# A change to a kernel

A Trainium2 kernel in Tile. Each change is traced through the code before it is run; then its result is given, and at the end why.

## The inputs

From the reference program:

~~~python
D_MODEL = 1024
BATCH = 1
SEQ = 512
DEPTH = 1
DEC_BATCH = 1
DEC_SEQ = 1024
PAST_LEN = 128
D_MIX = D_MODEL
D_ATTN = D_MIX // 2
D_POOL = D_MIX - D_ATTN
HEAD_DIM = 64
N_HEADS = D_ATTN // HEAD_DIM
N_KV_HEADS = 2
GROUP = N_HEADS // N_KV_HEADS
D_Q = N_HEADS * HEAD_DIM
D_KV = N_KV_HEADS * HEAD_DIM
POOL_WINDOWS = (2, 4, 8, 16)
N_POOL_GROUPS = len(POOL_WINDOWS)
POOL_GROUP_DIM = D_POOL // N_POOL_GROUPS
D_IN = D_Q + 2 * D_KV + D_POOL
D_FF = 4 * D_MODEL
GRID_W = 64
ROPE_THETA = 10000.0
Q_BLOCK = 128
EPS = 1e-6
N_MOD = 6
kernel_name = "hymba_attn_pool_encoder"
_first_inputs = setup_inputs
_drawn_inputs = setup_inputs
def setup_inputs(seed: int = 0) -> dict:
    key = jax.random.key(seed)
    ks = jax.random.split(key, 20)
    f32 = jnp.float32
    def nrm(k, shape, scale):
        return jax.random.normal(k, shape, f32) * scale
    def gain(k, shape):
        return 1.0 + 0.02 * jax.random.normal(k, shape, f32)
    return {
        "x_prompt": nrm(ks[0], (BATCH, SEQ, D_MODEL), 1.0),
        "x_sample": nrm(ks[1], (DEC_BATCH, DEC_SEQ, D_MODEL), 1.0),
        "c_prompt": nrm(ks[2], (BATCH, D_MODEL), 1.0),
        "c_sample": nrm(ks[3], (DEC_BATCH, D_MODEL), 1.0),
        "w_ada": nrm(ks[4], (DEPTH, D_MODEL, N_MOD * D_MODEL), 0.5 * D_MODEL ** -0.5),
        "b_ada": nrm(ks[5], (DEPTH, N_MOD * D_MODEL), 0.01),
        "g_pre_mix": gain(ks[6], (DEPTH, D_MODEL)),
        "g_post_mix": gain(ks[7], (DEPTH, D_MODEL)),
        "g_pre_mlp": gain(ks[8], (DEPTH, D_MODEL)),
        "g_post_mlp": gain(ks[9], (DEPTH, D_MODEL)),
        "w_in": nrm(ks[10], (DEPTH, D_MODEL, D_IN), D_MODEL ** -0.5),
        "g_q": gain(ks[11], (DEPTH, HEAD_DIM)),
        "g_k": gain(ks[12], (DEPTH, HEAD_DIM)),
        "w_pool": nrm(ks[13], (DEPTH, N_POOL_GROUPS, POOL_GROUP_DIM, POOL_GROUP_DIM), POOL_GROUP_DIM ** -0.5),
        "pool_scale": gain(ks[14], (DEPTH, D_POOL)),
        "w_out": nrm(ks[15], (DEPTH, D_MIX, D_MODEL), D_MIX ** -0.5),
        "w_ff1": nrm(ks[16], (DEPTH, D_MODEL, D_FF), D_MODEL ** -0.5),
        "w_ff2": nrm(ks[17], (DEPTH, D_FF, D_MODEL), D_FF ** -0.5),
    }
def setup_inputs(seed=0):
    import zlib
    import numpy as np
    out = dict(_first_inputs(seed))
    spreads = {}
    factors = {'b_ada': 3.901,
     'g_pre_mix': 8.0,
     'g_post_mix': 23.143,
     'g_pre_mlp': 98.729,
     'g_post_mlp': 105.773,
     'g_q': 118.64,
     'g_k': 121.396,
     'pool_scale': 68.161}
    for name, (base, spread) in spreads.items():
        noise = np.random.default_rng([zlib.crc32(name.encode()), seed]).standard_normal(out[name].shape)
        drawn = base * np.exp(spread * noise) if base else spread * noise
        out[name] = __import__('jax').numpy.asarray(drawn.astype(out[name].dtype))
    for name, factor in factors.items():
        out[name] = (out[name] * factor).astype(out[name].dtype)
    return out
def setup_inputs(seed=0):
    import zlib
    import numpy as np
    out = dict(_drawn_inputs(seed))
    spreads = {}
    factors = {'g_pre_mlp': 2.675, 'g_post_mlp': 2.771, 'g_q': 8.0, 'g_k': 8.0}
    for name, (base, spread) in spreads.items():
        noise = np.random.default_rng([zlib.crc32(name.encode()), seed]).standard_normal(out[name].shape)
        drawn = base * np.exp(spread * noise) if base else spread * noise
        out[name] = __import__('jax').numpy.asarray(drawn.astype(out[name].dtype))
    for name, factor in factors.items():
        out[name] = (out[name] * factor).astype(out[name].dtype)
    return out
~~~

## The kernel

This version passes the check below. Parts that the changes do not touch are left out, as marked.

~~~python
from contextlib import ExitStack
import concourse.bass as bass
import concourse.tile as tile
from concourse import mybir
from concourse._compat import with_exitstack
F32 = mybir.dt.float32
F32R = mybir.dt.float32r
I32 = mybir.dt.int32
BF16 = mybir.dt.bfloat16
AF = mybir.ActivationFunctionType
AL = mybir.AluOpType
AX = mybir.AxisListType
PSUM = bass.MemoryType.PSUM
KB = 8
NFB = 32
EPS = 1e-6
MAGIC = float(0x5F3759DF)
V_GPM, V_GQM, V_GPL, V_GQL, V_PS, V_B, V_C = 0, 8, 16, 24, 32, 36, 84
NV = 100
def weave(fg, bgs):
    credit = [0.0] * len(bgs)
    for _ in fg:
        for i, (bg, rate) in enumerate(bgs):
            credit[i] += rate
            while credit[i] >= 1.0:
                credit[i] -= 1.0
                next(bg, None)
def drain(g):
    for _ in g:
        pass
def chain(*gs):
    for g in gs:
        yield from g
@with_exitstack
def hymba_encoder_layer(ctx, tc, xp, xs, ns_, vec, gqk, rope, edge, ident_in, w_ada_c,
                        w_in_k, w_in, w_pool, w_out, w_ff1, w_ff2, yp, ys):
    nc = tc.nc
    T = {0: 512, 1: 1024}
    NH = {0: 1, 1: 2}
    X = {0: xp, 1: xs}
    Y = {0: yp, 1: ys}
    def open_pool(name, bufs=1, **kw):
        g = tc.tile_pool(name=name, bufs=bufs, reuse_waits="tile", **kw)
        p = g.__enter__()
        return p, (lambda: g.__exit__(None, None, None))
    def open_each(prefix, n, **kw):
        ps = [open_pool(f"{prefix}{i}", **kw) for i in range(n)]
        def close():
            for _, c in reversed(ps):
                c()
        return [p for p, _ in ps], close
    const = ctx.enter_context(tc.tile_pool(name="const", bufs=1))
    rpool = ctx.enter_context(tc.tile_pool(name="rpool", bufs=2))
    st_p = ctx.enter_context(tc.tile_pool(name="stats", bufs=2))
    dram = ctx.enter_context(tc.tile_pool(name="dram", bufs=1, space=bass.MemoryType.DRAM))
    ps_mm = ctx.enter_context(tc.tile_pool(name="ps_mm", bufs=2, space=PSUM))
    ps_m = ctx.enter_context(tc.tile_pool(name="ps_m", bufs=1, space=PSUM))
# ... lines 58 to 60 left out
    q_d = {c: dram.tile([4, 64, 2, 2, T[c]], F32, name=f"q_d{c}") for c in (0, 1)}
    a_d = {c: dram.tile([4, 2, 2, 64, T[c]], F32, name=f"a_d{c}") for c in (0, 1)}
    p_d = {c: dram.tile([4, 128, T[c]], F32, name=f"p_d{c}") for c in (0, 1)}
    u_d = dram.tile([4, 128, 1024], F32, name="u_d")
    f_d = dram.tile([7, 14, 128, 512], F32, name="f_d")
    fl_d = dram.tile([2, 4, 128, 512], F32, name="fl_d")
    s1_d = dram.tile([16, 128, 512], F32, name="s1_d")
    x1_d = {c: dram.tile([8, 128, T[c]], F32, name=f"x1_d{c}") for c in (0, 1)}
    dma = nc.sync.dma_start
    put = nc.scalar.dma_start
    vt = const.tile([128, NV], F32, name="vt")
    dma(vt, vec)
    ident = const.tile([128, 128], F32, name="ident")
    dma(ident, ident_in)
    ones = const.tile([128, 128], F32, name="ones")
    nc.vector.memset(ones, 1.0)
    mod = const.tile([128, 48, 2], F32, name="mod")
    a_mix = const.tile([128, KB, 2], F32, name="a_mix")
    a_mlp = const.tile([128, KB, 2], F32, name="a_mlp")
    gg_mix = const.tile([128, KB, 2], F32, name="gg_mix")
    gg_mlp = const.tile([128, KB, 2], F32, name="gg_mlp")
    edge_t = const.tile([128, 4, 2, 8], F32, name="edge_t")
    wp = const.tile([128, 4, 128], F32, name="wp")
    def bvec(off, n):
        return vt[:, off:off + n].unsqueeze(2).to_broadcast([128, n, 2])
    sc = const.tile([128, 2, KB], F32, name="sc")
# ... lines 87 to 91 left out
    def load_raw(src, n=1024):
        r = rpool.tile([128, 1024], F32, tag="raw", name="raw")
        dma(r[:, :n], src)
        return r
    wp_ = [None]
    def load_w(src, n=1024, dst=None):
        r = load_raw(src, n)
        if dst is None:
            fh, fl = (wp_[0].tile([128, 1024], F32R, tag=t, name=t)[:, :n] for t in ("wh", "wl"))
        else:
            fh, fl = dst()
        nc.scalar.activation(out=fh, in_=r[:, :n], func=AF.Copy)
        nc.vector.tensor_tensor(fl, r[:, :n], fh.bitcast(F32), AL.subtract)
        return tuple(f.rearrange("p (k m) -> p k m", m=128) for f in (fh, fl))
    w_seq = []
    w_ready = []
    AHEAD = 2
    def next_w():
        while w_seq and len(w_ready) < AHEAD + 1:
            w_ready.append(load_w(*w_seq.pop(0)))
        return w_ready.pop(0)
    def mm_tile():
        return ps_mm.tile([128, 512], F32, tag="mm", name="mm")
    def block(ps, wh, wl, acts, ks=range(KB)):
        for i, k in enumerate(ks):
            ah, al = acts[k]
            nc.tensor.matmul(ps, lhsT=wh[:, k, :], rhs=ah, start=(i == 0), stop=False)
            nc.tensor.matmul(ps, lhsT=wh[:, k, :], rhs=al, start=False, stop=False)
            nc.tensor.matmul(ps, lhsT=wl[:, k, :], rhs=ah, start=False, stop=(i == len(ks) - 1))
            if i % 2 or i == len(ks) - 1:
                yield
    def rsqrt_small(out, ms, shape, pool, tag):
        t = pool.tile(shape, F32, tag=tag + "t", name="rs_t")
        nc.vector.tensor_scalar(out.bitcast(I32), ms.bitcast(I32), -0.5, MAGIC, op0=AL.mult, op1=AL.add)
        for _ in range(3):
            nc.vector.tensor_tensor(t, out, out, AL.mult)
            nc.vector.scalar_tensor_tensor(t, t, -0.5, ms, op0=AL.mult, op1=AL.mult)
            nc.vector.scalar_tensor_tensor(out, t, 1.5, out, op0=AL.add, op1=AL.mult)
    def norm_bc(ms, n=4, keep=False):
        rs = st_p.tile([128, n], F32, tag="nv_rs", name="nv_rs")
        rsqrt_small(rs, ms, [128, n], st_p, "nv")
        r = ps_m.tile([128, n * 128], F32, tag="m", name="nv_r")
        for j in range(n):
            nc.tensor.matmul(r[:, j * 128:(j + 1) * 128], lhsT=rs[:, j:j + 1].to_broadcast([128, 128]),
                             rhs=ident, start=True, stop=True)
        if keep:
            return r
        rt = st_p.tile([128, n * 128], F32, tag="nv_R", name="nv_R")
        nc.scalar.activation(out=rt, in_=r, func=AF.Copy)
        return rt
    def square_sums(m, sq, first, last):
        n = m.shape[1]
        for j in range(n):
            nc.tensor.matmul(m[:, j:j + 1], lhsT=sq[:, j * 128:(j + 1) * 128], rhs=ones[:, 0:1],
                             start=first and j == 0, stop=last and j == n - 1)
    def sums_tile(n=4):
        return ps_m.tile([128, 512], F32, tag="m", name="nv_m")[:, 0:n]
    def norm_sums(m, keep=False):
        n = m.shape[1]
        ms = st_p.tile([128, n], F32, tag="nv_ms", name="nv_ms")
        nc.vector.tensor_scalar(ms, m, 1.0 / 1024.0, EPS, op0=AL.mult, op1=AL.add)
        return norm_bc(ms, n, keep)
    def norm_vec(sqs, keep=False):
        m = sums_tile(sqs[0].shape[1] // 128)
        for i, sq in enumerate(sqs):
            square_sums(m, sq, i == 0, i == len(sqs) - 1)
        return norm_sums(m, keep)
    def sumsq_add(ss, src, m, eng):
        sq = ss if m == 0 else st_p.tile([128, 512], F32, tag="sq", name="sq")[:, :src.shape[-1]]
        nc.scalar.activation(out=sq, in_=src, func=AF.Square)
        if 0 < m < KB - 1:
            eng.tensor_tensor(ss, ss, sq, AL.add)
        return sq
    def modulate(xt, R, a, sh, hh, hl, pin=False, eng=None):
        (eng or nc.vector).tensor_tensor(xt, xt, R, AL.mult)
        ins = nc.scalar.activation(out=xt, in_=xt, func=AF.Identity, bias=sh, scale=a)
        if pin:
            tc.keep_in_program_order(ins)
        nc.scalar.activation(out=hh, in_=xt, func=AF.Copy)
        nc.vector.tensor_tensor(hl, xt, hh.bitcast(F32), AL.subtract)
    def gemv_part(c, jb, r, cb, out):
        return nc.vector.tensor_tensor_reduce(out=out, in0=r, in1=cb, op0=AL.mult, op1=AL.add,
                                              scale=1.0, scalar=0.0, accum_out=mod[:, jb, c:c + 1])
    def mod_mix(c, k):
        mc = mod[:, k:k + 9:8, c]
        nc.vector.tensor_tensor(mc, mc, vt[:, V_B + k:V_B + k + 9:8], AL.add)
        nc.vector.scalar_tensor_tensor(a_mix[:, k, c:c + 1], mod[:, 8 + k, c:c + 1], 1.0,
                                       vt[:, V_GPM + k:V_GPM + k + 1], op0=AL.add, op1=AL.mult)
    def gemv_done(c, j0):
        mc = mod[:, j0:j0 + 8, c]
        nc.vector.tensor_tensor(mc, mc, vt[:, V_B + j0:V_B + j0 + 8], AL.add)
        if j0 == 16:
            nc.vector.tensor_tensor(gg_mix[:, :, c], mc, vt[:, V_GQM:V_GQM + 8], AL.mult)
        if j0 == 32:
            nc.vector.scalar_tensor_tensor(a_mlp[:, :, c], mc, 1.0, vt[:, V_GPL:V_GPL + 8],
                                           op0=AL.add, op1=AL.mult)
        if j0 == 40:
            nc.vector.tensor_tensor(gg_mlp[:, :, c], mc, vt[:, V_GQL:V_GQL + 8], AL.mult)
    def gemv_cols(c, cb, lo=16, hi=48, pool=None):
        late = []
        for jb in range(lo, hi):
# ... lines 193 to 197 left out
            else:
                r = pool.tile([128, 1024], F32, tag="g", name="g", bufs=2)
# ... lines 200 to 208 left out
    def make_cb(c, cb, pool=None, tag="m"):
        for hf in range(2):
            m = (pool or ps_m).tile([128, 512], F32, tag=tag, name="cbm")
            for k in range(4):
                kb = hf * 4 + k
                nc.tensor.matmul(m[:, k * 128:(k + 1) * 128],
                                 lhsT=sc[:, c, kb:kb + 1].to_broadcast([128, 128]), rhs=ident,
                                 start=True, stop=True)
            nc.scalar.activation(out=cb[:, hf * 512:(hf + 1) * 512], in_=m, func=AF.Copy)
    attc, attc_close = open_pool("attc", side="right")
    inp, inp_close = open_pool("inp", side="right")
    attp, attp_close = open_pool("attp", side="right")
    pq, pq_close = open_pool("pq", side="right")
    pd, pd_close = open_pool("pd", side="right")
    pc, pc_close = open_each("pc", 3, side="right")
    pa, pa_close = open_pool("pa")
    pb, pb_close = open_each("pb", KB)
    ac = {0: attp, 1: attc}
    vst = {c: ac[c].tile([128, T[c] // 128, 2, 2, 64], F32R, name=f"vst{c}") for c in (1, 0)}
    kst = {c: ac[c].tile([128, 2, T[c]], F32, name=f"kst{c}") for c in (1, 0)}
    cb0 = inp.tile([128, 1024], F32, name="cb0")
    tabs = inp.tile([128, 4, 8, 64], F32, name="tabs")
    def tmp(name, tag):
        return inp.tile([128, 512], F32, tag=tag, name=name, bufs=2)
    def setup_rest():
        dma(edge_t, edge)
        dma(wp.rearrange("p g d -> p (g d)"), w_pool)
        gt = tmp("gt", "y")
        dma(gt[:, 0:128], gqk.partition_broadcast(128))
        nc.vector.tensor_scalar(gt[:, 0:64], gt[:, 0:64], 0.125, None, op0=AL.mult)
        cst = tmp("cs", "t2")
        dma(cst, rope)
        cs = cst.rearrange("p (a b d) -> p a b d", a=2, b=8)
        def gb(lo):
            return gt[:, lo:lo + 32].unsqueeze(1).to_broadcast([128, 8, 32])
        yield
        for qk in range(2):
            o = 64 * qk
            nc.vector.tensor_tensor(tabs[:, 2 * qk, :, 0:32], cs[:, 0], gb(o), AL.mult)
            nc.vector.tensor_tensor(tabs[:, 2 * qk, :, 32:64], cs[:, 0], gb(o + 32), AL.mult)
            nc.vector.scalar_tensor_tensor(tabs[:, 2 * qk + 1, :, 0:32], cs[:, 1], -1.0, gb(o + 32),
                                           op0=AL.mult, op1=AL.mult)
            nc.vector.tensor_tensor(tabs[:, 2 * qk + 1, :, 32:64], cs[:, 1], gb(o), AL.mult)
            yield
    R_t = {}
    h_t = {}
    n_post = [0]
    s2 = ps_s.tile([128, 1024], F32, tag="s", name="s2")
    def pre_norm(hf):
        ms = st_p.tile([128, 4], F32, tag="pn_ms", name="pn_ms")
        for j in range(4):
            x = raw_tile()
            dma(x, ns_[hf * 4 + j])
            nc.scalar.activation(out=x, in_=x, func=AF.Square, accum_out=ms[:, j:j + 1])
            yield
        nc.vector.tensor_scalar(ms, ms, 1.0 / 1024.0, EPS, op0=AL.mult, op1=AL.add)
        R_t[1, hf] = norm_bc(ms)
        yield
    def raw_tile():
        return rpool.tile([128, 1024], F32, tag="raw", name="raw")
    def make_h(c, hf, pool):
        R = R_t[c, hf]
        xs2 = []
        def load():
            k = 2 * len(xs2)
            x2 = inp.tile([128, 1024], F32, tag="g", name="g", bufs=2) if hf and k < 4 else raw_tile()
            x2 = x2.rearrange("p (k t) -> p k t", k=2)
            dma(x2, X[c][k:k + 2, :, hf * 512:(hf + 1) * 512].rearrange("k p t -> p k t"))
            xs2.append(x2)
        if hf:
            load()
            load()
        for k in range(KB):
            if hf == 0:
                mod_mix(c, k)
            hh = pool[k].tile([128, 512], F32R, name=f"hh{hf}_{k}")
            hl = pool[k].tile([128, 512], F32R, name=f"hl{hf}_{k}")
            if k // 2 == len(xs2):
                load()
            x2 = xs2[k // 2]
            modulate(x2[:, k % 2], R, a_mix[:, k, c:c + 1], mod[:, k, c:c + 1], hh, hl,
                     eng=nc.vector)
            h_t[c, hf, k] = (hh, hl)
            yield
    def evac(ps, t=None):
        t = inp.tile([128, 528], F32, tag="pl", name="xT", bufs=3)[:, :512] if t is None else t
        nc.scalar.activation(out=t, in_=ps, func=AF.Copy)
        return t
    def natural(xT, pool=None, tag="t", out=None):
        t = (pool or ps_t).tile([128, 512], F32, tag=tag, name="nat") if out is None else out
        for j in range(4):
            nc.tensor.transpose(t[:, j * 128:(j + 1) * 128], xT[:, j * 128:(j + 1) * 128], ident)
        return t
    def qk_post(c, hf, xT, blk):
        is_q = blk < 4
        n_post[0] += 1
        t = natural(xT, ps_m, "m") if n_post[0] % 2 else natural(xT, out=s2[:, 512:1024])
        yield
        sq = st_p.tile([128, 512], F32, tag="sq", name="sqh")
        nc.scalar.activation(out=sq, in_=t, func=AF.Square)
        ms = st_p.tile([128, 8], F32, tag="qms", name="qms")
        nc.vector.tensor_reduce(ms, sq.rearrange("p (g d) -> p g d", d=64), AX.X, AL.add)
        nc.vector.tensor_scalar(ms, ms, 1.0 / 64.0, EPS, op0=AL.mult, op1=AL.add)
        rs = st_p.tile([128, 8], F32, tag="qrs", name="qrs")
        rsqrt_small(rs, ms, [128, 8], st_p, "q")
        yield
        y = tmp("y", "y")
        nc.vector.tensor_tensor(y.rearrange("p (g d) -> p g d", d=64), t.rearrange("p (g d) -> p g d", d=64),
                                rs.unsqueeze(2).to_broadcast([128, 8, 64]), AL.mult)
        b0 = hf * 4
        tC = tabs[:, 0 if is_q else 2, b0:b0 + 4, :].unsqueeze(2).to_broadcast([128, 4, 2, 64])
        tS = tabs[:, 1 if is_q else 3, b0:b0 + 4, :].unsqueeze(2).to_broadcast([128, 4, 2, 64])
        t2 = tmp("t2", "t2")
        y4, b4 = (z.rearrange("p (j h d) -> p j h d", j=4, h=2) for z in (y, t2))
        nc.vector.tensor_tensor(b4[:, :, :, 0:32], y4[:, :, :, 32:64], tS[:, :, :, 0:32], AL.mult)
        nc.vector.tensor_tensor(b4[:, :, :, 32:64], y4[:, :, :, 0:32], tS[:, :, :, 32:64], AL.mult)
        nc.vector.tensor_tensor(y4, y4, tC, AL.mult)
        nc.vector.tensor_tensor(y, y, t2, AL.add)
        yield
        tt = natural(y)
        hl = inp.tile([128, 2, 512], F32R, tag="rh", name="rh", bufs=2)
        nc.scalar.activation(out=hl[:, 0], in_=tt, func=AF.Copy)
        nc.vector.tensor_tensor(hl[:, 1], tt, hl[:, 0].bitcast(F32), AL.subtract)
        sl = slice(hf * 512, (hf + 1) * 512)
        if is_q:
            for h in range(2):
                put(q_d[c][blk, :, h, :, sl], hl[h * 64:h * 64 + 64].bitcast(F32))
        else:
            for p in range(2):
                for h in range(2):
                    put(kst[c][p * 64:p * 64 + 64, h, sl], hl[h * 64:h * 64 + 64, p].bitcast(F32))
        yield
    def v_post(c, hf, xT):
        t = natural(xT)
        tv = t.rearrange("p (j h d) -> p j h d", j=4, h=2)
        vh = vst[c][:, hf * 4:hf * 4 + 4, :, 0, :]
        vl = vst[c][:, hf * 4:hf * 4 + 4, :, 1, :]
        nc.scalar.activation(out=vh, in_=tv, func=AF.Copy)
        nc.vector.tensor_tensor(vl, tv, vh.bitcast(F32), AL.subtract)
        yield
    u_t = {}
    def u_evac(ps, g):
        u = pq.tile([128, 8 + 512 + 8], F32, name=f"up{g}")
        nc.gpsimd.memset(u[:, 0:8], 0.0)
        nc.gpsimd.memset(u[:, 520:528], 0.0)
        u_t[g] = u
        nc.scalar.activation(out=u[:, 8:520], in_=ps, func=AF.Copy)
    def u_load(g, f, u):
        lo, hi = (8, 528) if f == 0 else (0, 520)
        e = 0 if f == 0 else 520
        nc.gpsimd.memset(u[:, e:e + 8], 0.0)
        dma(u[:, lo:hi], u_d[g, :, f * 512 + lo - 8:f * 512 + hi - 8])
    def u_post(c, g, buf=None):
        w = 2 << g
        hw = w // 2
        for f in range(NH[c]):
            if c:
                u, nx = buf
                u_load(g, f, u)
                yield
            else:
                u = u_t[g]
                nx = inp.tile([128, 528], F32, tag="pl", name="pl", bufs=3)
            cur, off, width, step = u, 8 - hw, 512 + w - 1, 1
            for lv in range(g + 1):
                width -= step
                nc.vector.tensor_tensor(nx[:, :width], cur[:, off:off + width],
                                        cur[:, off + step:off + step + width], AL.add)
                cur, off = nx, 0
                step *= 2
                yield
            mx = u[:, 8:520]
            ends = []
            if f == 0:
                ends.append((0, hw, 0))
            if f == NH[c] - 1 and hw > 1:
                ends.append((513 - hw, 512, 1))
            for lo, hi, e in ends:
                nc.vector.tensor_tensor(cur[:, lo:hi], cur[:, lo:hi], edge_t[:, g, e, 0:hi - lo], AL.mult)
            nc.vector.scalar_tensor_tensor(mx, cur[:, :512], 1.0 / w, mx, op0=AL.mult, op1=AL.subtract)
            yield
            pp = ps_t.tile([128, 512], F32, tag="t", name="pp")
            nc.tensor.matmul(pp, lhsT=wp[:, g, :], rhs=mx, start=True, stop=True)
            nc.scalar.activation(out=mx, in_=pp, func=AF.Copy, scale=vt[:, V_PS + g:V_PS + g + 1])
            put(p_d[c][g, :, f * 512:f * 512 + 512], mx)
            yield
    STRIPES = (4, 5, 0, 1, 2, 3, 6, 7, 8, 9)
    def in_proj_p():
        make_cb(0, cb0, ps_t, "t")
        make_cb(1, cb1, ps_t, "t")
        pss = [mm_tile() for _ in range(2)]
        pss += [ps_t.tile([128, 512], F32, tag="t", name="tb") for _ in range(2)]
        pss += [s2[:, 0:512], s2[:, 512:1024], ps_x.tile([128, 512], F32, tag="x", name="xb")]
        hp = []
        ss = st_p.tile([128, 512], F32, tag="ss", name="ss")
        for k in range(KB):
            t = pd.tile([128, 512], F32, name=f"hp{k}")
            dma(t, xp[k])
            hp.append(t)
        for k in range(KB):
            if k == 0:
                nc.scalar.activation(out=ss, in_=hp[k], func=AF.Square)
            else:
                sq = st_p.tile([128, 512], F32, tag="sq", name="sq")
                nc.scalar.activation(out=sq, in_=hp[k], func=AF.Square)
                nc.vector.tensor_tensor(ss, ss, sq, AL.add)
        R = norm_vec([ss])
        late = []
        def sample_part(lag):
            while len(late) > lag:
                jb, r = late.pop(0)
                tc.keep_in_program_order(gemv_part(1, jb, r, cb1, r))
        for k in range(KB):
            for jb in (k, 8 + k):
                r = pa.tile([128, 1024], F32, tag="ga", name="ga", bufs=7)
                dma(r, w_ada_c[jb])
                junk = inp.tile([128, 528], F32, tag="pl", name="junk", bufs=3)[:, :512].bitcast(BF16)
                ins = gemv_part(0, jb, r, cb0, junk)
                if k:
                    tc.keep_in_program_order(ins)
                late.append((jb, r))
            w = pb[k].tile([128, 7, 128], F32, name=f"pw{k}")
            dma(w.rearrange("p b m -> p (b m)"), w_in_k[k])
            mod_mix(0, k)
            nc.vector.tensor_tensor(hp[k], hp[k], R, AL.mult)
            nc.scalar.activation(out=hp[k], in_=hp[k], func=AF.Identity, bias=mod[:, k, 0:1], scale=a_mix[:, k, 0:1])
            sample_part(4)
            for i in range(7):
                nc.tensor.matmul(pss[i], lhsT=w[:, i, :], rhs=hp[k], start=(k == 0), stop=(k == KB - 1))
                yield
        xs_ = {}
        for i in (2, 3, 0, 4, 5, 1):
            xs_[STRIPES[i]] = evac(pss[i], pq.tile([128, 512], F32, name=f"xp{i}"))
        u_evac(pss[6], 0)
        sample_part(0)
        yield
        posts.append(qk_post(0, 0, xs_[4], 4))
        posts.append(qk_post(0, 0, xs_[0], 0))
        posts.append(v_post(0, 0, xs_[5]))
        posts.append(u_post(0, 0))
        rp = run_posts()
        for g in range(1, 4):
            w = pc[3 - g].tile([128, 8, 128], F32, name=f"pu{g}")
            dma(w, w_in[6 + g].rearrange("p k m -> p (k m)"))
            ps = mm_tile()
            for k in range(KB):
                nc.tensor.matmul(ps, lhsT=w[:, k, :], rhs=hp[k], start=(k == 0), stop=(k == KB - 1))
                if k % 2:
                    next(rp, None)
                yield
            u_evac(ps, g)
            posts.append(u_post(0, g))
        for b in (1, 2, 3):
            posts.append(qk_post(0, 0, xs_[b], b))
        rest.append(rp)
    S_IN = (4, 5, 9, 0, 8, 1, 7, 2, 6, 3)
    def in_proj_s():
        pend = []
        ws = {}
        for blk, hf in [(b, f) for f in range(2) for b in S_IN[:3]] + [(b, f) for b in S_IN[3:] for f in range(2)]:
            if hf == 0:
                ws[blk] = next_w()
            wh, wl = ws[blk]
            ps = mm_tile()
            for _ in block(ps, wh, wl, [h_t[1, hf, k] for k in range(KB)]):
                if pend and next(pend[0], 1) == 1:
                    pend.pop(0)
                yield
            if blk < 5:
                pend.append(qk_post(1, hf, evac(ps), blk))
            elif blk == 5:
                pend.append(v_post(1, hf, evac(ps)))
            else:
                put(u_d[blk - 6, :, hf * 512:(hf + 1) * 512], evac(ps))
        while pend:
            if next(pend[0], 1) == 1:
                pend.pop(0)
            yield
    def attention(c, pool):
        n = T[c]
        nkb = n // 128
        ns = n // 512
        units = [(qb, j) for j in range(4) for qb in range(nkb)]
        state = {}
        def qk(u, h):
            qb, j = units[u]
            kv = j // 2
            if h == 0:
                qc = 1
                if qb % qc == 0:
                    q2 = pool.tile([128, 2, 2, qc * 128], F32, tag="q", name="q", bufs=2)
                    for dup in range(2):
                        dma(q2[dup * 64:dup * 64 + 64],
                                            q_d[c][j, :, :, :, qb * 128:(qb + qc) * 128])
                    state["q"] = q2
                q = state["q"][:, :, :, qb % qc * 128:qb % qc * 128 + 128].bitcast(F32R)
                ph = pool.tile([128, nkb, 2, 128], F32R, tag="ph", name="ph", bufs=2)
                pl = pool.tile([128, nkb, 2, 128], F32R, tag="pl", name="pl", bufs=2)
                state[u] = {"q": q, "ph": ph, "pl": pl}
            q = state[u]["q"]
            s = ps_s.tile([128, 1024], F32, tag="s", name="s") if c else s2
            for f in range(ns):
                for p in range(2):
                    nc.tensor.matmul(s[:, f * 512:(f + 1) * 512], lhsT=q[:, h, p, :],
                                     rhs=kst[c][:, kv, f * 512:(f + 1) * 512].bitcast(F32R),
                                     start=(p == 0), stop=(p == 1))
            mx = st_p.tile([128, 1], F32, tag="amx", name="amx", bufs=3)
            den = st_p.tile([128, 1], F32, tag="aden", name="aden", bufs=3)
            nc.vector.tensor_reduce(mx, s[:, :n], AX.X, AL.max, negate=True)
            pr = pool.tile([128, n], F32, tag="p", name="p", bufs=3)
            nc.scalar.activation(out=pr, in_=s[:, :n], func=AF.Exp, bias=mx, accum_out=den)
            nc.vector.reciprocal(den, den)
            if h == 0:
                nc.scalar.activation(out=pr, in_=pr, func=AF.Copy, scale=den)
            else:
                nc.vector.tensor_scalar(pr, pr, den, None, op0=AL.mult)
            state[u][h] = pr
        def tr(u, h, f):
            pr = state[u][h]
            t = ps_t.tile([128, 4, 128], F32, tag="t", name="pT")
            for k in range(4):
                nc.tensor.transpose(t[:, k, :], pr[:, (4 * f + k) * 128:(4 * f + k + 1) * 128], ident)
            hi = state[u]["ph"][:, 4 * f:4 * f + 4, h, :]
            lo = state[u]["pl"][:, 4 * f:4 * f + 4, h, :]
            nc.scalar.activation(out=hi, in_=t, func=AF.Copy)
            nc.vector.tensor_tensor(lo, t, hi.bitcast(F32), AL.subtract)
        def pv(u):
            qb, j = units[u]
            kv = j // 2
            st = state.pop(u)
            x = ps_x.tile([128, 2, 128], F32, tag="x", name="x")
            for k in range(nkb):
                v = vst[c][:, k, kv].rearrange("p a d -> p (a d)")
                nc.tensor.matmul(x, lhsT=v, rhs=st["ph"][:, k], start=(k == 0), stop=False)
                nc.tensor.matmul(x, lhsT=v, rhs=st["pl"][:, k], start=False, stop=(k == nkb - 1))
                if k % 4 == 3:
                    yield
            ao = pool.tile([128, 2, 128], F32, tag="ao", name="ao", bufs=2)
            nc.scalar.activation(out=ao, in_=x, func=AF.Copy)
            put(a_d[c][j].rearrange("h p d t -> (p d) h t")[:, :, qb * 128:(qb + 1) * 128], ao)
        nu = len(units)
        for i in range(2 * nu + 3):
            if i < 2 * nu:
                qk(i // 2, i % 2)
                yield
            if 1 <= i <= 2 * nu:
                for f in range(ns):
                    tr((i - 1) // 2, (i - 1) % 2, f)
                    yield
            if i >= 3 and i % 2 == 1:
                yield from pv((i - 3) // 2)
    ss_t = {}
    acc = {}
    hb = {}
    ring = [[], 0]
    land_ = [None, 0]
    def land():
        return land_[0].tile([128, 512], F32, tag="x", name="x", bufs=land_[1])
    def pair():
        pools, n = ring
        ring[1] += 1
        n %= sum(b for _, b in pools)
        for i, (pool, b) in enumerate(pools):
            if n < b:
                return tuple(pool.tile([128, 512], F32R, tag=f"f{t}{i}", name=f"f{t}", bufs=b) for t in "hl")
            n -= b
    def hi_lo(c, hf):
        return [(t[:, 0], t[:, 1]) for t in hb[c, hf]]
    acts_ = {}
    def out_prep(c, hf, pool, n, lands=None):
        sl = slice(hf * 512, (hf + 1) * 512)
        acts = acts_[c, hf] = {}
        def landing():
            return lands.pop(0) if lands else pool.tile([128, 512], F32, tag="l", name="l", bufs=4)
        for k in (4, 5, 6, 7, 0, 1, 2, 3):
            r = landing()
            if k < 4:
                r2 = landing()
                for p, z in enumerate((r, r2)):
                    for h in range(2):
                        dma(z[h * 64:h * 64 + 64], a_d[c][k, h, p, :, sl])
                nc.vector.tensor_tensor(r, r, r2, AL.add)
            else:
                dma(r, p_d[c][k - 4, :, sl])
            hh, hl = (pool.tile([128, 512], F32R, tag=f"o{t}", name=f"o{t}", bufs=n) for t in "hl")
            nc.scalar.activation(out=hh, in_=r, func=AF.Copy)
            nc.vector.tensor_tensor(hl, r, hh.bitcast(F32), AL.subtract)
            acts[k] = (hh, hl)
            yield
    def out_proj(c, hf):
        acts = acts_.pop((c, hf))
        yield
        ss = st_p.tile([128, 512], F32, tag="ss", name="ss")
        for m in range(KB):
            wh, wl = next_w()
            ps = mm_tile()
            yield from block(ps, wh, wl, acts, ks=(4, 5, 6, 7, 0, 1, 2, 3))
            nc.scalar.activation(out=acc[c, hf][m], in_=ps, func=AF.Copy)
            sq = sumsq_add(ss, acc[c, hf][m], m, nc.vector)
        ss_t[c, hf] = ss, sq
    def out_post(c, hf):
        sl = slice(hf * 512, (hf + 1) * 512)
        R = norm_vec(ss_t[c, hf])
        yield
        sqs = []
        if c == 0:
            sums = sums_tile()
        else:
            ss = st_p.tile([128, 512], F32, tag="ss", name="ss2")
        for m in range(KB):
            mx = acc[c, hf][m]
            xt = land()
            dma(xt, X[c][m, :, sl])
            nc.vector.scalar_tensor_tensor(mx, mx, gg_mix[:, m, c:c + 1], R, op0=AL.mult, op1=AL.mult)
            nc.vector.tensor_tensor(mx, mx, xt, AL.add)
            put(x1_d[c][m, :, sl], mx)
            if c == 0:
                nc.scalar.activation(out=xt, in_=mx, func=AF.Square)
                sqs.append(xt)
                if m > 1:
                    square_sums(sums, sqs[m - 2], m == 2, False)
            else:
                sq = sumsq_add(ss, mx, m, nc.vector)
            yield
        if c == 0:
            for m in (KB - 2, KB - 1):
                square_sums(sums, sqs[m], False, m == KB - 1)
            R2 = norm_sums(sums)
        else:
            R2 = norm_vec([ss, sq])
        yield
        if c == 1 and hf == 1:
            yield from combine_h(R2)
            return
        for m, (hh, hl) in enumerate(hi_lo(c, hf)):
            modulate(acc[c, hf][m], R2, a_mlp[:, m, c:c + 1], mod[:, 24 + m, c:c + 1], hh, hl)
            yield
    def ffn_ops(groups):
        ops = []
        g0 = done = 0
        for gi, G in enumerate(groups):
            first, last = gi == 0, gi == len(groups) - 1
            while done < min(g0 + G + 1, NFB):
                ops.append(((w_ff1[done],), done, None))
                done += 1
            for m in range(KB):
                ops.append(((w_ff2[m, :, g0:g0 + G, :], G * 128), None, (m, g0, G, first, last)))
            g0 += G
        return ops
    def sumsq_last(c, hf, m, t0, n, fin):
        a = acc[c, hf][m][:, t0:t0 + n]
        if m == 0 and t0 == 0:
            ss_t[c, hf] = st_p.tile([128, 512], F32, tag="ss", name="ssf")
        ss = ss_t[c, hf][:, t0:t0 + n]
        sq = sumsq_add(ss, a, m, nc.vector)
        if m == KB - 1:
            fin((c, hf, [ss, sq], t0, n))
    def ffn(c, ops, fin):
        f_t = {}
# ... lines 668 to 690 left out
    SGROUPS = ((0, 5), (10, 5), (20, 4))
    LAST0 = 28
    PAIRS = [(g0 + i, g0 + G + i) for g0, G in SGROUPS for i in range(G)] + [(28, 30), (29, 31)]
    NE = 12
    hop = {}
    stage_ = [None]
    def stage():
        return stage_[0].tile([128, 512], F32, tag="x", name="x", bufs=12)
    def prod(ps, w, b, start=True):
        wh, wl = w
        n = len(b)
        for k, (bh, bl) in enumerate(b):
            for i, (x, y) in enumerate(((wh, bh), (wh, bl), (wl, bh))):
                nc.tensor.matmul(ps, lhsT=x[:, k, :], rhs=y, start=start and k == i == 0,
                                 stop=k == n - 1 and i == 2, skip_group_check=not start)
            if k % 2 or k == n - 1:
                yield
    def split(hi, lo, x):
        nc.scalar.activation(out=hi, in_=x, func=AF.Copy)
        nc.vector.tensor_tensor(lo, x, hi.bitcast(F32), AL.subtract)
    made = set()
    def combine_h(R2):
        a0, a1 = acc[1, 0], acc[1, 1]
        def put_op(p, k, x):
            t = hop[p][k]
            split(t[:, 0], t[:, 1], x)
# ... lines 717 to 745 left out
        for k in range(4):
            hop[P4].append(eb[k].tile([128, 2, 512], F32R, tag="a", name="hT"))
# ... lines 748 to 750 left out
    def hops(p):
        return [(t[:, 0], t[:, 1]) for t in hop[p]]
    def w_pair(x, n=1024):
        h, l = (wp_[0].tile([128, 1024], F32R, tag=t, name=t)[:, :n] for t in ("wh", "wl"))
        split(h, l, x)
        return tuple(f.rearrange("p (k m) -> p k m", m=128) for f in (h, l))
    def w_two(x):
        w = w_pair(x)
        return [tuple(f[:, 4 * i:4 * i + 4] for f in w) for i in range(2)]
    def ff1_s(need, ahead):
        seq = [(e, True, False) for e in range(NE)] + [(i, False, i < NE) for i in range(len(PAIRS))]
        n_raw = [0]
        def raw(i, q, early):
            if early:
                t = raw_tile()
            else:
                r = n_raw[0] % 6
                n_raw[0] += 1
                t = raw_tile() if r < 2 else ed[r - 2].tile([128, 1024], F32, tag="a", name="rawx")
            dma(t, w_ff1[PAIRS[i][q]])
            return t
        raws = []
        def load_raws(upto):
            while len(raws) <= min(upto, len(seq) - 1):
                i, early, late = seq[len(raws)]
                raws.append([raw(i, q, early) for q in range(1 if early else 2)])
# ... lines 777 to 802 left out
        for n in range(len(order) - 1):
            if order[n][1] == P4 and order[n + 1][1] in (P1, P5):
                order[n], order[n + 1] = order[n + 1], order[n]
        order[-5:] = [order[n] for n in (-4, -5, -2, -3, -1)]
        count = [0]
        def prepare(upto):
            while gens and count[0] < upto:
                i, g = gens[0]
                got = next(g, None)
                if got is None:
                    gens.pop(0)
                    continue
                ready[i, got[0]] = got[1]
                count[0] += 1
        bank = {}
        s = {}
        f = {}
        def square(x, src):
            nc.scalar.activation(out=x, in_=src, func=AF.Relu)
            nc.scalar.activation(out=x, in_=x, func=AF.Square)
        for n, (i, p, early, late) in enumerate(order):
# ... lines 824 to 829 left out
            if p == P1 or (p == P6 and late):
                bank[i, "a"] = ps_f.tile([128, 512], F32, tag="a", name="pa", bufs=3)
            if p == P5:
                bank[i, "c"] = ps_f.tile([128, 512], F32, tag="c", name="pc", bufs=2)
                if late:
                    s["l", i] = stage()
                    dma(s["l", i], s1_d[i])
            if p == P7 and late:
                f[i, 0] = stage()
                dma(f[i, 0], f_d[P1, i])
            ps = mm_tile() if p == P2 else bank[i, "c" if p in (P5, P3) else "a"]
            yield from prod(ps, w, hops(p), p in (P1, P2, P5) or (p == P6 and late))
            if p == P1:
                s[1] = stage()
# ... lines 844 to 872 left out
            if i >= 14:
                for q, x in enumerate(f.pop((i, q), None) for q in range(4)):
                    if x is not None:
                        put(fl_d[i - 14, q], x)
            elif p == P4:
                ff2_factors(i, *(f.pop((i, q)) for q in range(4)))
    def ff2_factors(i, f11, f12, f21, f22):
        dma(f_d[P2, i], f21)
        dma(f_d[P3, i], f22)
        t1, t2, t4 = stage(), stage(), stage()
        nc.vector.tensor_tensor(t1, f12, f11, AL.subtract)
        dma(f_d[P5, i], t1)
        nc.vector.tensor_tensor(f12, f22, f12, AL.subtract)
        dma(f_d[P7, i], f12)
        nc.vector.tensor_tensor(t2, f22, t1, AL.subtract)
        dma(f_d[P6, i], t2)
        nc.vector.tensor_tensor(t4, f21, t2, AL.subtract)
        dma(f_d[P4, i], t4)
    f_ring = []
    f_n = [0]
    def f_tile():
        f_n[0] += 1
        return f_ring[(f_n[0] - 1) % len(f_ring)].tile([128, 2, 512], F32R, tag="a", name="fo")
    def ff2_s(pools):
# ... lines 897 to 905 left out
        def load_f(q):
            n = loaded[0]
            if n >= len(owner) or (n + 1 >= 12 and owner[n + 1 - 12] >= q):
                return False
            loaded[0] += 2
            r = raw_tile()
# ... lines 912 to 920 left out
            for h in range(2):
                t = f_tile()
                split(t[:, 0], t[:, 1], r[:, h * 512:h * 512 + 512])
                fo.setdefault(keys[h], []).append((t[:, 0], t[:, 1]))
            return True
        def load_a(g, j, which):
            if g == len(SGROUPS):
                return
            g0, G = SGROUPS[g]
            m, pool, d = (2 * j, pools["wra"], ra) if which == "a" else (2 * j + 1, pools["wrb"], rb)
            t = pool[j].tile([128, 1280], F32, tag="a", name=f"wr{which}{j}")[:, :2 * G * 128]
            dma(t.rearrange("p (k m) -> p k m", m=128), w_ff2[m, :, g0:g0 + 2 * G, :])
            d[g, j] = t
        def sums(g, j):
            n = SGROUPS[g][1] * 128
            a11, a12, a21, a22 = ra[g, j][:, :n], ra[g, j][:, n:], rb[g, j][:, :n], rb[g, j][:, n:]
            s1 = pools["wrx"][j].tile([128, 640], F32, tag="a", name=f"wx{j}")[:, :n]
            rx[g, j] = s1
            nc.vector.tensor_tensor(s1, a21, a22, AL.add)
            nc.vector.tensor_tensor(a21, a11, a21, AL.subtract)
            nc.vector.tensor_tensor(a11, s1, a11, AL.subtract)
            nc.vector.tensor_tensor(a12, a12, a11, AL.subtract)
        def prepare(upto):
            while todo and len(ready) < upto:
                g, p, j = todo.pop(0)
                g0, G = SGROUPS[g]
                n = G * 128
                if (g, p) == (0, P1) and j < 2:
                    src = raw_tile()[:, :n]
                    dma(src.rearrange("p (k m) -> p k m", m=128), w_ff2[2 * j, :, g0:g0 + G, :])
                else:
                    src = rx[g, j] if p == P5 else (rb if p in (P7, P4) else ra)[g, j]
                    src = src if p == P5 else src[:, n:] if p in (P2, P3, P4) else src[:, :n]
                ready[g, p, j] = w_pair(src, n)
        def load_k(m, pool):
            r = load_raw(w_ff2[m, :, LAST0:NFB, :], 512)[:, :512]
            t = pool.tile([128, 2, 512], F32R, name=f"wk{m}")
            split(t[:, 0], t[:, 1], r)
            wk[m] = tuple(t[:, q].rearrange("p (k m) -> p k m", m=128) for q in range(2))
# ... lines 960 to 969 left out
        Q = [[pools["accp"].tile([128, 512], F32, name=f"q{m}_{j}") for j in range(4)] for m in range(4)]
# ... lines 971 to 974 left out
        for g, p, j in steps:
# ... lines 976 to 981 left out
            if p == P1:
                load_a(g, j, "b")
            if lastg and p == P4 and j:
                load_k(j - 1, pools["kp0"])
            prepare(3)
            load_f(q)
            if p == P1:
                chain_[j] = ps_g.tile([128, 512], F32, tag=f"a{j}", name="pa")
# ... lines 990 to 992 left out
            for c in {P1: (c11,), P2: (c11,), P5: (c12, c22), P6: (c12,), P3: (c12,), P7: (c22,), P4: (c21,)}[p]:
                if g == 0 and p in (P1, P5, P4):
                    nc.scalar.activation(out=c[j], in_=ps, func=AF.Copy)
                else:
# ... lines 997 to 1004 left out
        for hf, t0, n in ((0, 0, 512), (1, 0, 256), (1, 256, 256)):
            for m in range(KB):
                if hf == 0 and 3 <= m + 2 < KB:
                    load_k(m + 2, pools["kp"])
                b = banks % 6
                banks += 1
                ps = (mm_tile() if b < 2 else ps_g.tile([128, 512], F32, tag=f"a{b - 2}", name="pb"))[:, :n]
                yield from prod(ps, wk[m], [tuple(x[:, t0:t0 + n] for x in fo["last", hf, k][0]) for k in range(4)])
                a = acc[1, hf][m][:, t0:t0 + n]
                nc.vector.tensor_tensor(a, a, ps, AL.add)
                sumsq_last(1, hf, m, t0, n, pools["fin"])
    def finish(c, hf, sqs, t0=0, n=512, lands=4):
        sl = slice(hf * 512 + t0, hf * 512 + t0 + n)
        g = 512 // n
        steps = range(0, KB, g)
        xts = {}
        def load(m):
            xts[m] = land()
            dma(xts[m].rearrange("p (m t) -> p m t", m=g), x1_d[c][m:m + g, :, sl].rearrange("m p t -> p m t"))
        for m in steps[:lands]:
            load(m)
        R = norm_vec(sqs, True)
        yield
        for m in steps:
            if m not in xts:
                load(m)
            for i in range(g):
                a = acc[c, hf][m + i][:, t0:t0 + n]
                xt = xts[m][:, i * n:i * n + n]
                out = a if g == 1 else xt
                gg = gg_mlp[:, m + i, c:c + 1]
                nc.vector.scalar_tensor_tensor(a, a, gg, R, op0=AL.mult, op1=AL.mult)
                (nc.gpsimd if c and m + i in (0, 2, 4) else nc.vector).tensor_tensor(out, a, xt, AL.add)
                yield
                yield
            dma(Y[c][m:m + g, :, sl].rearrange("m p t -> p m t"),
                (a if g == 1 else xts[m]).rearrange("p (m t) -> p m t", m=g))
    posts = []
    rest = []
    def run_posts():
        while posts:
            for _ in posts.pop(0):
                yield
    cb1 = pa.tile([128, 1024], F32, name="cb1")
# ... lines 1049 to 1054 left out
    wpool = ctx.enter_context(tc.tile_pool(name="wpool", bufs=3, reuse_waits="tile"))
# ... lines 1056 to 1063 left out
    def first_w(n):
        for _ in range(n):
            w_ready.append(load_w(*w_seq.pop(0)))
            yield
# ... lines 1068 to 1083 left out
    def hb_tiles(pools, name):
        return [p.tile([128, 2, 512], F32R, tag="a", name=f"{name}{i}") for i, p in enumerate(pools)]
    def acc_tiles(pools, name):
        ts = [p.tile([128, 2, 512], F32, tag="a", name=f"{name}{i}") for i, p in enumerate(pools)]
        return [ts[m % 4][:, m // 4] for m in range(KB)]
# ... lines 1089 to 1102 left out
    cb = f0.tile([128, 1056], F32, name="cb")
    def gemv_rest():
        make_cb(0, cb[:, 0:1024])
        yield from gemv_cols(0, cb[:, 0:1024], 40)
        make_cb(1, cb[:, 0:1024])
        yield from gemv_cols(1, cb[:, 0:1024])
        for g in range(4):
            yield from u_post(1, g, (cb[:, 0:528], cb[:, 528:1056]))
# ... lines 1111 to 1114 left out
    def after_attention():
        yield from bg
        yield from gv
        att1_close()
        attc_close()
        fa, fa_close = open_pool("fa", side="right")
        right[:] = fa, fa_close
        yield from out_prep(1, 0, fa, 14)
# ... lines 1123 to 1145 left out
    for n, p in enumerate((P5, P6, P3, P7)):
        hop[p] = [et[4 * n + k].tile([128, 2, 512], F32R, name=f"h{p}_{k}") for k in range(4)]
    hop[P4] = []
    op = out_post(1, 1)
    def need(p):
        while p not in made and p not in (P1, P2):
            next(op)
        if p == P4:
            drain(op)
# ... lines 1155 to 1157 left out
    def ahead():
        next(f2_)
# ... lines 1160 to 1164 left out
    ps_g = ctx.enter_context(tc.tile_pool(name="ps_g", bufs=1, space=PSUM, reuse_waits="tile"))
# ... lines 1166 to 1174 left out
    def close_w():
        for z in (wrb_close, wrx_close):
            z()
        pools["kp"], c = open_pool("kp")
        f2, c2 = open_pool("f2")
        last_close.extend((c2, c))
        land_[:] = f2, 8
    pools.update(accp=accp, kp0=kp0, wrx=wrx, wra=wra, wrb=wrb, close=close_w,
                 fin=lambda a: fin.append(finish(*a, lands=8)))
    for _ in chain(f2_, [0]):
        if fin and next(fin[0], 1) == 1:
            fin.pop(0)
    for f in fin:
# ... lines 1188 to 1190 left out
_ORDER = ["xp", "xs", "ns_", "vec", "gqk", "rope", "edge", "ident", "w_ada_c", "w_in_k", "w_in", "w_pool",
# ... lines 1192 to 1194 left out
    def a(name):
        return np.asarray(i[name])
    def cols(v):
        return v.reshape(-1, 128).T
    def xt(v):
        return v[0].T.reshape(8, 128, -1)
    def stat(w):
        k, m = w.shape
        return w.reshape(k // 128, 128, m // 128, 128).transpose(2, 1, 0, 3)
# ... lines 1204 to 1232 left out
def kernel(**inputs):
# ... lines 1234 to 1236 left out
    arrs = _layout(inputs)
    nc = bacc.Bacc("TRN2", target_bir_lowering=False, num_devices=1)
    feed, args = {}, []
    for n in _ORDER:
        feed[f"in_{n}"] = arrs[n]
        args.append(nc.dram_tensor(f"in_{n}", arrs[n].shape, mybir.dt.from_np(arrs[n].dtype), kind="ExternalInput").ap())
    for n, t in (("yp", 512), ("ys", 1024)):
        args.append(nc.dram_tensor(f"out_{n}", (8, 128, t), F32, kind="ExternalOutput").ap())
# ... lines 1245 to 1251 left out
~~~

## The check

Each version is built for the chip and then run in the instruction-level simulator with its race detector on. The run must end, and the outputs must be finite and agree with the reference within bounds. A version can fail by a data race, a semaphore race, a deadlock, NaN or inf, wrong values, a read of memory that it has not written, or a refusal by the build. The simulator fills memory that was never written with NaN and refuses most reads of bytes that still belong to an earlier tile. Tile gives a tile its slot at its first write; tiles of one tag take their slots in the order in which the code first writes them, while other ready work may be reordered; a deadlock over slots is found when the kernel is built. The race detector takes semaphore waits and drains, with what follows from them, as order. Queue order serves between TensorE's matmuls and transposes, except in the row-tile case below; on another engine it does not order a compute instruction's write after an earlier compute instruction's read, whatever the distance. It also counts as data races, when nothing orders them, two engines on one PSUM bank and 32-partition quadrant, reads included; two matmuls from different row tiles of one tiling mode into one bank and quadrant; and two Pool instructions in which different Q7 cores both read or both write the same 16 partitions, the cores being counted from each operand's start partition. A wait on an engine's compute instruction covers its earlier compute instructions. Most reads of SBUF or PSUM bytes last written under another tensor's name are refused, padding included.

## Change 1, to the kernel above

~~~diff
--- before.py
+++ after.py
@@ -336,7 +336,8 @@
         else:
             for p in range(2):
                 for h in range(2):
-                    put(kst[c][p * 64:p * 64 + 64, h, sl], hl[h * 64:h * 64 + 64, p].bitcast(F32))
+                    r = (p + hf) % 2 * 64
+                    put(kst[c][r:r + 64, h, sl], hl[h * 64:h * 64 + 64, p].bitcast(F32))
         yield
     def v_post(c, hf, xT):
         t = natural(xT)
@@ -507,10 +508,11 @@
                 state[u] = {"q": q, "ph": ph, "pl": pl}
             q = state[u]["q"]
             s = ps_s.tile([128, 1024], F32, tag="s", name="s") if c else s2
-            for f in range(ns):
-                for p in range(2):
-                    nc.tensor.matmul(s[:, f * 512:(f + 1) * 512], lhsT=q[:, h, p, :],
-                                     rhs=kst[c][:, kv, f * 512:(f + 1) * 512].bitcast(F32R),
+            for p in range(2):
+                for f in range(ns):
+                    r = slice(f * 64, f * 64 + 64) if c and p else slice(0, 128)
+                    nc.tensor.matmul(s[:, f * 512:(f + 1) * 512], lhsT=q[r, h, p, :],
+                                     rhs=kst[c][r, kv, f * 512:(f + 1) * 512].bitcast(F32R),
                                      start=(p == 0), stop=(p == 1))
             mx = st_p.tile([128, 1], F32, tag="amx", name="amx", bufs=3)
             den = st_p.tile([128, 1], F32, tag="aden", name="aden", bufs=3)
~~~

### Trace

1. The hunks.
- Hunk 1 (`qk_post`, K branch): the destination partitions of the `put` into `kst[c]` become `r = (p + hf) % 2 * 64`. The source, `h` and `sl` are unchanged.
- Hunk 2 (`qk`): the loops are swapped, `p` outer and `f` inner. For `c and p` the operands are 64 partitions, `f*64 : f*64+64`. Outputs `s[:, f*512:(f+1)*512]` and flags are unchanged. No new tile, tag or semaphore.

2. Layout of `kst` after hunk 1. `hl[:, 0]` is hi and `hl[:, 1]` is lo.
- c=0: hf=0 only, so r = p*64, as before.
- c=1, hf=0, columns 0:512: p=0 (hi) goes to rows 0:64, p=1 (lo) to rows 64:128.
- c=1, hf=1, columns 512:1024: p=0 gives r=64, p=1 gives r=0, so lo is in rows 0:64 and hi in rows 64:128.
Is any byte left unwritten? For each hf, r takes both 0 and 64 for both `h`, so all of `kst[1]` [128, 2, 1024] is written once under the same name. No other printed line reads `kst`.

3. Layout of q. `dma(q2[dup * 64:dup * 64 + 64], q_d[c][j, ...])` for dup 0 and 1 puts the same 64 rows in both halves. `q[:, h, 0]` is [qh; qh] and `q[:, h, 1]` is [ql; ql]. Both halves are written before the first matmul reads them.

4. Values, c=1 (ns=2, n=1024). The matmuls are issued in this order:
- A, p=0 f=0: rows 0:128, s[:, 0:512] = qh·kh + qh·kl, start.
- B, p=0 f=1: rows 0:128, s[:, 512:1024] = qh·kl + qh·kh, start. The swap is invisible because q is duplicated.
- C, p=1 f=0: rows 0:64, adds ql·kh, since hf=0 hi sits in rows 0:64.
- D, p=1 f=1: rows 64:128, adds ql·kh, since hf=1 hi sits in rows 64:128.
Only ql·kl is dropped. It is the product of two rounding residuals, so its relative size is the square of the hi rounding error. Do the large gains expose it? g_q ≈ 118.64·8 ≈ 949 and g_k ≈ 971 give scores of order 949·971·8·0.125 ≈ 9e5. The Trainium skill does not say how many bits F32R keeps. At 11 bits the dropped term is about 9e5·2^-24 ≈ 0.05, the size of one fp32 ulp (0.06) at that magnitude, so it adds little to existing rounding. At 8 bits it would be about 9e5·2^-18 ≈ 3, shifting only rows whose top two scores are that close among gaps of order 1e5. A small risk stays here.

5. Values, c=0: ns=1 and `c and p` is false, so both matmuls use `slice(0, 128)` into `s2[:, 0:512]`. The sequence is identical to the old one.

6. Accumulation flags. `s` is [128, 1024] fp32, 4096 bytes a partition, two banks, with f=0 in the first and f=1 in the second. Two groups are now open at once: does B's start clear A's bits? The Trainium skill, "PSUM — Partial Sum Buffer", says `first_mm` clears only the bank holding the output. A clears bank 0 and B clears bank 1. C and D, with M=128, find their bits set on all four quadrants and add.

7. Row tiles on one bank. The same page warns that writes from different row tiles of one tiling mode into one bank and quadrant collide. C is row tile 0 and D is row tile 64 of the 64-row mode.
- Within a call, C writes bank 0 and D writes bank 1, which are disjoint.
- A against C and B against D share a bank. A and B use the full 128 rows, another tiling mode whose rows contain the smaller tile, and matmuls complete in program order by that page.
- Across calls, f fixes both the row tile and the bank offset in the tile. At i=0, i=31 and i=63 alike, row tile 0 writes the first bank of `s` and row tile 64 the second. The line opening `ps_s` is left out.
- If successive `s` tiles reuse a slot, the new A waits on the release after `tensor_reduce(mx, s[:, :n], ...)` and the Exp. Those readers waited on D, and a wait on D covers C.
- Neighbours on TensorE (`tr`, `pv`, woven work) write other live PSUM tiles with 128-row operands, so they use other banks.

8. Legality of the new operands. The Trainium skill, "TensorE: Matmul & The Clock Gate", requires the tile row to match the operands' start partition, at 0/32/64/96. In D both `q[r, ...]` and `kst[c][r, ...]` start at 64 with K=64, and in C both start at 0. The output starts at partition 0 with N=512, one bank. Dtype stays F32R on both, in SBUF. Whether float32r is restricted in row-tiled mode the Trainium skill does not say.

9. Dependencies. The `put` count is unchanged at four per call, and Tile orders the narrower reads after those DMAs through the same tiles. No waits are removed and slot use is unchanged.

10. Weighing. No fault was found that is certain. The riskiest new access is D, row tile 64 issued directly after C. It is closed by `s[:, f * 512:(f + 1) * 512]`, which sends the two to different banks, and hunk 1 places hi under D's rows. Remaining risks, in order: a refusal of the 64-row float32r matmul or the interleaved groups, then the dropped ql·kl term. The version is expected to pass.

Verdict before the run: it passes the check (chance of passing: 77 in 100).

### Result

The version passed the check. It also gave the right result on a Trainium2 chip.

## Why change 1 passed

A near version failed with a data race:

~~~text
PsumBankConflict: PSUM bank conflict (core 0): PE WRITE(s2_168) and the earlier PE WRITE(s2_168) both use PSUM bank 3, partitions 0-31, and nothing orders them: the earlier instruction is PE instruction #215 and engine PE is only synchronized with PE instructions through #201. PSUM collision: two Tensor Engine matmuls from different row tiles (stationary operands at SBUF partitions 0 and 64, tiling mode 64x128) write the same PSUM bank quadrant (partitions 0-127 and 0-127) without ordering. The PE array runs different row tiles of one tiling mode concurrently; on trn2 this is NRT error 1004 (PSUM_COLLISION) at 4 or more fp32 columns per matmul and silently wrong sums at 1-2 columns.
[cut]
~~~

From that version to this one:

~~~diff
--- before.py
+++ after.py
@@ -337,9 +337,6 @@
             for p in range(2):
                 for h in range(2):
-                    n = min(T[c] // 2, 512)
-                    for i in range(512 // n):
-                        t0 = hf * 512 + i * n
-                        r = (p + t0 // (T[c] // 2)) % 2 * 64
-                        put(kst[c][r:r + 64, h, t0:t0 + n], hl[h * 64:h * 64 + 64, p, i * n:i * n + n].bitcast(F32))
+                    r = (p + hf) % 2 * 64
+                    put(kst[c][r:r + 64, h, sl], hl[h * 64:h * 64 + 64, p].bitcast(F32))
         yield
     def v_post(c, hf, xT):
@@ -512,12 +509,10 @@
             q = state[u]["q"]
             s = ps_s.tile([128, 1024], F32, tag="s", name="s") if c else s2
-            half = n // 2
-            for f in range(ns):
-                nc.tensor.matmul(s[:, f * 512:(f + 1) * 512], lhsT=q[:, h, 0, :],
-                                 rhs=kst[c][:, kv, f * 512:(f + 1) * 512].bitcast(F32R), start=True, stop=False)
-            for f in range(2):
-                r = slice(f * 64, f * 64 + 64)
-                nc.tensor.matmul(s[:, f * half:(f + 1) * half], lhsT=q[r, h, 1, :],
-                                 rhs=kst[c][r, kv, f * half:(f + 1) * half].bitcast(F32R), start=False, stop=True)
+            for p in range(2):
+                for f in range(ns):
+                    r = slice(f * 64, f * 64 + 64) if c and p else slice(0, 128)
+                    nc.tensor.matmul(s[:, f * 512:(f + 1) * 512], lhsT=q[r, h, p, :],
+                                     rhs=kst[c][r, kv, f * 512:(f + 1) * 512].bitcast(F32R),
+                                     start=(p == 0), stop=(p == 1))
             mx = st_p.tile([128, 1], F32, tag="amx", name="amx", bufs=3)
             den = st_p.tile([128, 1], F32, tag="aden", name="aden", bufs=3)
~~~

The risk lies in the two `p == 1` score matmuls for `c = 1`, which run in row tiles 0 and 64. The deciding rule is in the Trainium skill, "PSUM — Partial Sum Buffer", and the message agrees with it: different row tiles of one tiling mode must not write one bank and quadrant unordered.

The bank split keeps the change right: `s[:, f * 512:(f + 1) * 512]` gives each row tile 512 fp32 columns, 2048 bytes, a whole bank of its own. For `c = 0`, `ns` is 1, so `for f in range(ns)` issues only one matmul for `p == 1`, and its 512 scores fill one bank of `s2`. The guard `if c and p else slice(0, 128)` keeps that matmul on full 128-row operands; without it there would still be only row tile 0 and no second row tile to collide with.

The near version ran `for f in range(2)` whatever `c` was. For `c = 0`, `half = n // 2` is 256, so `s[:, f * half:(f + 1) * half]` put columns 0:256 and 256:512 of `s2` in one bank, with `q[r, h, 1, :]` starting at partitions 0 and 64. That fits the message: two PE writes to `s2_168`, bank 3, tiling mode 64x128. The message gives no source lines, but among the printed lines only these two matmuls write `s2` with 64-row operands.

On values, `r = (p + hf) % 2 * 64` places hi under each row tile. The omitted lo·lo product stayed within bounds, in the simulator and on the chip.

The trace in hindsight. Steps 5 and 7 decided it: step 7 put C and D in separate banks, and step 5 showed that `c = 0` has `ns` = 1 and issues no row tiles, where the near version issued two. The trace did not work out what would happen if the 512 columns of `c = 0` were split over two row tiles.

The result settles both open doubts: the 64-row float32r matmuls and the interleaved groups were accepted, and the dropped ql·kl term stayed within bounds. Step 7's claims on slot reuse of `s` and on "woven work" using 128-row operands rested partly on left-out lines. Step 4's 11-bit and 8-bit widths were guesses, offered as such.

To carry over. When a change splits a matmul into row tiles, compute the PSUM byte range of each row tile's output for every size the code serves, and check that no two row tiles of one tiling mode share a 2 KiB bank and quadrant unordered.
